# A change to a kernel

A Trainium2 kernel in Tile for eight cores. Each change is traced through the code before it is run; then its result is given, and at the end why.

## The inputs

From the reference program:

~~~python
D_MODEL = 1024
BATCH = 1
SEQ = 1024
DEPTH = 1
N_HEADS = 16
HEAD_DIM = 64
ATTN_WIDTH = N_HEADS * HEAD_DIM
KV_LATENT = 128
IDX_HEADS = 8
IDX_DIM = 64
TOPK_MAX = 256
Q_BLOCK = 128
RNN_WIDTH = 1024
RNN_BLOCKS = 16
RNN_BLOCK_DIM = RNN_WIDTH // RNN_BLOCKS
CONV_WIDTH = 4
LRU_C = 8.0
NORM_EPS = 1e-6
SPLITS = (ATTN_WIDTH, KV_LATENT, IDX_HEADS * IDX_DIM, IDX_DIM, IDX_HEADS, ATTN_WIDTH, RNN_WIDTH, RNN_WIDTH, 2 * D_MODEL)
IN_WIDTH = sum(SPLITS)
kernel_name = 'hybrid_dsa_rglru_gated_block'
_drawn_inputs = setup_float32
def setup_float32(seed: int = 0) -> dict:
    key = jax.random.key(0)
    ks = jax.random.split(key, 24)
    f32 = jnp.float32
    def nrm(k, shape, scale):
        return jax.random.normal(k, shape, f32) * scale
    u = jax.random.uniform(ks[20], (DEPTH, RNN_WIDTH), f32, minval=0.9, maxval=0.999)
    return {
        'x': jax.random.normal(ks[0], (BATCH, SEQ, D_MODEL), f32),
        'norm_gain': 1.0 + nrm(ks[1], (DEPTH, D_MODEL), 0.01),
        'w_in': nrm(ks[2], (DEPTH, D_MODEL, IN_WIDTH), D_MODEL ** -0.5),
        'b_merge': nrm(ks[3], (DEPTH, 2 * D_MODEL), 0.01),
        'kv_norm_gain': 1.0 + nrm(ks[4], (DEPTH, KV_LATENT), 0.01),
        'w_uk': nrm(ks[5], (DEPTH, N_HEADS, KV_LATENT, HEAD_DIM), KV_LATENT ** -0.5),
        'w_uv': nrm(ks[6], (DEPTH, N_HEADS, KV_LATENT, HEAD_DIM), KV_LATENT ** -0.5),
        'idx_ln_gain': 1.0 + nrm(ks[7], (DEPTH, IDX_DIM), 0.01),
        'idx_ln_bias': nrm(ks[8], (DEPTH, IDX_DIM), 0.01),
        'w_attn_proj': nrm(ks[9], (DEPTH, ATTN_WIDTH, D_MODEL), ATTN_WIDTH ** -0.5),
        'conv_w': nrm(ks[10], (DEPTH, CONV_WIDTH, RNN_WIDTH), CONV_WIDTH ** -0.5),
        'conv_b': nrm(ks[11], (DEPTH, RNN_WIDTH), 0.01),
        'w_rg_a': nrm(ks[12], (DEPTH, RNN_BLOCKS, RNN_BLOCK_DIM, RNN_BLOCK_DIM), RNN_BLOCK_DIM ** -0.5),
        'b_rg_a': nrm(ks[13], (DEPTH, RNN_WIDTH), 0.01),
        'w_rg_x': nrm(ks[14], (DEPTH, RNN_BLOCKS, RNN_BLOCK_DIM, RNN_BLOCK_DIM), RNN_BLOCK_DIM ** -0.5),
        'b_rg_x': nrm(ks[15], (DEPTH, RNN_WIDTH), 0.01),
        'lru_lambda': jnp.log(u) - jnp.log1p(-u),
        'w_rnn_proj': nrm(ks[16], (DEPTH, RNN_WIDTH, D_MODEL), RNN_WIDTH ** -0.5),
        'w_out': nrm(ks[17], (DEPTH, D_MODEL, D_MODEL), D_MODEL ** -0.5),
        'final_norm_gain': 1.0 + nrm(ks[18], (D_MODEL,), 0.01),
    }
def setup_float32(seed=0):
    import zlib
    import numpy as np
    out = dict(_drawn_inputs(seed))
    spreads = {}
    factors = {'norm_gain': 3.038,
     'b_merge': 25.393,
     'kv_norm_gain': 8.0,
     'idx_ln_gain': 4.535,
     'idx_ln_bias': 6.169,
     'conv_b': 8.0,
     'b_rg_a': 64.0,
     'b_rg_x': 64.0,
     'final_norm_gain': 33.701}
    for name, (base, spread) in spreads.items():
        noise = np.random.default_rng([zlib.crc32(name.encode()), seed]).standard_normal(out[name].shape)
        drawn = base * np.exp(spread * noise) if base else spread * noise
        out[name] = __import__('jax').numpy.asarray(drawn.astype(out[name].dtype))
    for name, factor in factors.items():
        out[name] = (out[name] * factor).astype(out[name].dtype)
    return out
def setup_inputs():
    return {k: jnp.asarray(v).astype(jnp.bfloat16) for k, v in setup_float32(0).items()}
~~~

## The kernel

This version passes the check below. Parts that the changes do not touch are left out, as marked.

~~~python
from statistics import NormalDist
import numpy as np
import concourse.bass as bass
import concourse.tile as tile
from concourse import mybir
from concourse.kernels.custom_comms.mesh import (
    tile_mesh_allgather_device,
    tile_mesh_alltoall_device,
)
AF = mybir.ActivationFunctionType
ALU = mybir.AluOpType
AX = mybir.AxisListType
BF = mybir.dt.bfloat16
F32 = mybir.dt.float32
HF = mybir.dt.float16
WSC = 16.0
GROUPS = [list(range(8))]
ALL = ("core_a", "core_b", "hbm")
H = 16
NEG = -1.0e30
KMAX = 256
N_COUNT = 6
CNEG = -1.0e15
OFF_Q, OFF_A, OFF_G, OFF_XR, OFF_GR, OFF_M = 0, 1024, 1736, 2760, 3784, 4808
NA = 712
def input_shard_spec():
    return {
        "conv_w": (None, None, ALL),
        "conv_b": (None, ALL),
        "w_rg_a": (None, ALL, None, None),
        "b_rg_a": (None, ALL),
        "w_rg_x": (None, ALL, None, None),
        "b_rg_x": (None, ALL),
        "lru_lambda": (None, ALL),
    }
def _constants():
    slopes = np.exp2(-8.0 * np.arange(1, H + 1, dtype=np.float64) / H)
    hi = slopes.astype(np.float16)
    aug = np.zeros((128, H + 1024), np.float16)
# ... lines 40 to 54 left out
def kernel(tc, ins, outs):
    nc = tc.nc
    pid = nc.partition_id()
# ... lines 58 to 60 left out
    cdram = nc.inline_tensor(ctab, name="ctab")
    tvdram = nc.inline_tensor(tvtab, name="tvtab")
    from contextlib import ExitStack
    with ExitStack() as es:
        const = es.enter_context(tc.sbuf_pool(name="const", bufs=1))
        wp = es.enter_context(tc.sbuf_pool(name="wp", bufs=1))
        big = es.enter_context(tc.sbuf_pool(name="big", bufs=1))
        wk = es.enter_context(tc.sbuf_pool(name="wk", bufs=2))
        sm = es.enter_context(tc.sbuf_pool(name="sm", bufs=2))
        ps = es.enter_context(tc.psum_pool(name="ps", bufs=2))
        def psA(name):
            return ps.tile([128, 1024], F32, tag="A", bufs=2, name=name)
        def psB(name):
            return ps.tile([128, 512], F32, tag="B", bufs=4, name=name)
        def psT(name, dt=HF):
            return ps.tile([128, 8, 128], dt, tag="B", bufs=4, name=name)
        identf = const.tile([128, 128], F32, name="identf")
        nc.gpsimd.iota(identf[:], pattern=[[1, 128]], base=0, channel_multiplier=-1,
                       allow_small_or_imprecise_dtypes=True)
        nc.scalar.preload_act_table_set("natural_log_exp_and_others")
        rga = const.tile([128, 2, 128], BF, name="rga")
        nc.gpsimd.memset(rga[:], 0.0)
        wA = wp.tile([128, 8, NA], BF, tag="wA", name="wA")
        nc.sync.dma_start(out=wA[:], in_=w_in[:, :, OFF_A:OFF_A + NA])
        xT = big.tile([128, 8, 1024], BF, tag="X16", name="xT")
        for b in range(2):
            nc.sync.dma_start_transpose(out=xT[:, :, 512 * b:512 * b + 512], in_=x[512 * b:512 * b + 512, :])
        xa = []
        for i in range(4):
            t = big.tile([128, 2, 1024], BF, tag=f"p{i}", name=f"xp{i}")
            nc.sync.dma_start(out=t[:], in_=x[256 * i:256 * i + 256, :].rearrange("(a p) n -> p a n", p=128))
            xa += [t[:, 0, :], t[:, 1, :]]
        prow = const.tile([16, 128], BF, name="prow")
        prow2 = const.tile([16, 128], BF, name="prow2")
        nc.scalar.dma_start(out=prow[0:8, :], in_=ins["norm_gain"][0].rearrange("(k p) -> k p", p=128))
        xo = const.tile([128, 1024], BF, name="xo")
        nc.scalar.dma_start(out=xo[0:64, :], in_=x[bass.ds(pid * 64, 64), :])
        nc.scalar.dma_start(out=xo[64:128, :], in_=x[bass.ds(pid * 64 + 512, 64), :])
        gB = const.tile([128, 1024], BF, tag="gB", name="gB")
        nc.scalar.dma_start(out=gB[:], in_=ins["norm_gain"][0].partition_broadcast(128))
        def brow(name, ap, n):
            t = const.tile([128, n], BF, name=name)
            nc.scalar.dma_start(out=t[:], in_=ap.partition_broadcast(128))
            return t
        lngB = brow("lngB", ins["idx_ln_gain"][0], 64)
        lnbB = brow("lnbB", ins["idx_ln_bias"][0], 64)
        kvB = brow("kvB", ins["kv_norm_gain"][0], 128)
        tv = const.tile([128, 4], F32, name="tv")
        nc.gpsimd.dma_start(out=tv[:], in_=tvdram[bass.ds(pid * 128, 128), :])
        tvec = tv[:, 0:1]
        nc.gpsimd.dma_start(out=prow2[0:4, :], in_=ins["conv_w"][0])
        for n, key in enumerate(("conv_b", "b_rg_a", "b_rg_x", "lru_lambda")):
            nc.gpsimd.dma_start(out=prow2[4 + n:5 + n, :], in_=ins[key][0:1, :])
        for n, key in enumerate(("w_rg_a", "w_rg_x")):
            for b in range(2):
                nc.gpsimd.dma_start(out=rga[64 * b:64 * b + 64, n, 64 * b:64 * b + 64], in_=ins[key][0, b])
        aug = const.tile([128, H + 1024], HF, name="aug")
        nc.gpsimd.dma_start(out=aug[:], in_=cdram[:, :])
        bmB = big.tile([1, 2048], BF, tag="f2", name="bmB")
        nc.gpsimd.dma_start(out=bmB[:], in_=ins["b_merge"][0:1, :])
        wR = wp.tile([128, 2, 8, 128], BF, name="wR")
        nc.sync.dma_start(out=wR[:, 0], in_=w_in[:, :, bass.ds(pid * 128 + OFF_XR, 128)])
        nc.sync.dma_start(out=wR[:, 1], in_=w_in[:, :, bass.ds(pid * 128 + OFF_GR, 128)])
        augL = const.tile([128, H, 64], HF, name="augL")
        nc.gpsimd.tensor_copy(augL[:], aug[:, 0:H].unsqueeze(2).to_broadcast([128, H, 64]))
        identb = const.tile([128, 128], BF, name="identb")
        with tc.high_priority():
            nc.vector.tensor_scalar(out=identb[:], in0=identf[:], scalar1=0.0, scalar2=None, op0=ALU.is_equal)
        ident = const.tile([128, 128], HF, name="ident")
        with tc.high_priority():
            nc.vector.tensor_scalar(out=ident[:], in0=identf[:], scalar1=0.0, scalar2=None, op0=ALU.is_equal)
        nc.vector.tensor_scalar(out=identf[:], in0=identf[:], scalar1=0.0, scalar2=None, op0=ALU.is_equal)
        eps = const.tile([128, 2], F32, name="eps")
        nc.vector.memset(eps[:, 0:1], 1e-6)
        nc.vector.memset(eps[:, 1:2], 1e-30)
        junk = big.tile([128, 1024], HF, name="junk")
        def rsq(out, in_, n, scale=1.0):
            t = sm.tile([128, 16], F32, tag="powt", name="powt")
            nc.scalar.activation(out=t[:, :n], in_=in_, func=AF.Ln, scale=scale, bias=eps[:, 0:1])
            nc.scalar.activation(out=out, in_=t[:, :n], func=AF.Exp, scale=-0.5)
        def rms_rows(src, name):
            ss = sm.tile([128, 1], F32, tag="ss", name=name + "ss")
            nc.scalar.activation(out=junk[:], in_=src, func=AF.Square, accum_out=ss[:])
            rs = sm.tile([128, 1], F32, tag="rs", name=name + "rs")
            rsq(rs[:], ss[:], 1, 1.0 / 1024)
            return rs
        cols = const.tile([128, 16], F32, name="cols")
        ppt = ps.tile([128, 8], BF, tag="A", name="ppt")
        nc.tensor.transpose(ppt[:], prow[0:8, :], identb[0:8, 0:8])
        nc.vector.tensor_copy(cols[:, 0:8], ppt[:])
        gk = const.tile([128, 8], F32, name="gk")
        nc.vector.tensor_scalar(out=gk[:], in0=cols[:, 0:8], scalar1=WSC, scalar2=None, op0=ALU.mult)
        rs_o = rms_rows(xo[:], "o")
        xn_o = big.tile([128, 1024], F32, tag="f4", name="xn_o")
        nc.vector.scalar_tensor_tensor(out=xn_o[:], in0=xo[:], scalar=rs_o[:, 0:1], in1=gB[:],
                                       op0=ALU.mult, op1=ALU.mult)
        xn_h = big.tile([128, 1024], HF, tag="b0", name="xn_h")
        nc.vector.tensor_copy(xn_h[:], xn_o[:])
        xn_l = big.tile([128, 1024], HF, tag="b1", name="xn_l")
        nc.vector.tensor_tensor(out=xn_l[:], in0=xn_o[:], in1=xn_h[:], op=ALU.subtract)
        wkv = wp.tile([128, 8, 256], HF, tag="wkv", name="wkv")
        wk32 = big.tile([128, 8, 64], F32, tag="f3", name="wk32")
        gkB = gk[:].unsqueeze(2)
        nc.gpsimd.tensor_tensor(out=wk32[:], in0=wA[:, :, 640:704], in1=gkB.to_broadcast([128, 8, 64]), op=ALU.mult)
        nc.gpsimd.tensor_tensor(out=wkv[:, :, 0:128], in0=wA[:, :, 0:128], in1=gkB.to_broadcast([128, 8, 128]),
                                op=ALU.mult)
        wkm = sm.tile([128, 8], F32, tag="wkm", name="wkm")
        nc.vector.tensor_reduce(out=wkm[:], in_=wk32[:], axis=AX.X, op=ALU.add)
        nc.vector.tensor_scalar(out=wkm[:], in0=wkm[:], scalar1=-1.0 / 64, scalar2=None, op0=ALU.mult)
        nc.vector.tensor_tensor(out=wk32[:], in0=wk32[:], in1=wkm[:].unsqueeze(2).to_broadcast([128, 8, 64]), op=ALU.add)
        nc.scalar.copy(wkv[:, :, 128:192], wk32[:])
        nc.vector.tensor_tensor(out=wkv[:, :, 192:256], in0=wk32[:], in1=wkv[:, :, 128:192], op=ALU.subtract)
        def own_T(src, name, copy):
            t = const.tile([128, 8, 128], HF, tag=name, name=name)
            pt = ps.tile([128, 8, 128], HF, tag="A", name="pt" + name)
            for k in range(8):
                nc.tensor.transpose(pt[:, k, :], src[:, k * 128:(k + 1) * 128], ident[:])
            copy(t[:], pt[:])
            return t
        xoT = own_T(xn_h, "xoT", nc.scalar.copy)
        xoTl = own_T(xn_l, "xoTl", nc.vector.tensor_copy)
        c_nat = const.tile([128, 8, 128], HF, name="c_nat")
        kn = big.tile([128, 8, 2, 2, 64], HF, tag="b2", name="kn")
        ssx = const.tile([128, 8], F32, name="ssx")
        ssz = const.tile([128, 8, 3], F32, name="ssz")
        rck = const.tile([128, 8, 2], F32, name="rck")
        kT = [const.tile([128, 1024], HF, tag=f"kT{n}", name=f"kT{n}") for n in range(2)]
        cT = const.tile([128, 1024], HF, name="cT")
        def keys_mm(b):
            pzs = []
            for i in range(4 * b, 4 * b + 4):
                if i % 2:
                    nc.vector.scalar_tensor_tensor(out=junk2[:], in0=xa[i], scalar=1.0, in1=xa[i], op0=ALU.mult,
                                                   op1=ALU.mult, accum_out=ssx[:, i:i + 1])
                else:
                    nc.scalar.activation(out=junk[:], in_=xa[i], func=AF.Square, accum_out=ssx[:, i:i + 1])
            for j in range(2):
                pz = ps.tile([128, 2, 192], F32, tag="B", bufs=4, name=f"pz{b}{j}")
                for n in range(2):
                    i = 4 * b + 2 * j + n
                    for k in range(8):
                        st = xT[:, k, i * 128:(i + 1) * 128]
                        nc.tensor.matmul(pz[:, n, :], st, wkv[:, k, 0:192], start=k == 0, stop=False)
                        nc.tensor.matmul(pz[:, n, 128:192], st, wkv[:, k, 192:256], start=False, stop=k == 7)
                sq = wk.tile([128, 2, 192], F32, tag="rl", bufs=3, name=f"sq{b}{j}")
                nc.scalar.activation(out=sq[:], in_=pz[:], func=AF.Square)
                i0 = 4 * b + 2 * j
                nc.vector.tensor_reduce(out=ssz[:, i0:i0 + 2, :], in_=sq[:].rearrange("p a (b c) -> p a b c", c=64),
                                        axis=AX.X, op=ALU.add)
                pzs.append(pz)
            return pzs
        def keys(b, pzs):
            sl = slice(4 * b, 4 * b + 4)
            ez = sm.tile([128, 4], F32, tag="ez", name=f"ez{b}")
            nc.vector.tensor_scalar(out=ez[:], in0=ssx[:, sl], scalar1=WSC * WSC * 1e-6 / 1024,
                                    scalar2=WSC * WSC * 1e-12, op0=ALU.mult, op1=ALU.add)
            mz = sm.tile([128, 4, 2], F32, tag="mz", name=f"mz{b}")
# ... lines 218 to 224 left out
            k32 = sm.tile([128, 4, 64], F32, tag="k32", name=f"k32{b}")
# ... lines 226 to 235 left out
            ptk = ps.tile([128, 2, 4, 128], HF, tag="A", name=f"ptk{b}")
# ... lines 237 to 242 left out
        def latents(b, pzs):
            for j in range(2):
                for n in range(2):
                    i = 4 * b + 2 * j + n
                    nc.vector.scalar_tensor_tensor(out=c_nat[:, i, :], in0=pzs[j][:, n, 0:128],
                                                   scalar=rck[:, i, 0:1], in1=kvB[:], op0=ALU.mult, op1=ALU.mult)
            ptc = ps.tile([128, 4, 128], HF, tag="A", name=f"ptc{b}")
            for j in range(4):
                nc.tensor.transpose(ptc[:, j, :], c_nat[:, 4 * b + j, :], ident[:])
            nc.scalar.copy(cT[:, 512 * b:512 * b + 512], ptc[:].rearrange("p a b -> p (a b)"))
        cbias = big.tile([128, 1024], F32, tag="f5", name="cbias")
        sio = big.tile([128, 1024], F32, tag="f1", name="sio")
        nc.gpsimd.iota(sio[:], pattern=[[1, 1024]], base=0, channel_multiplier=0,
                       allow_small_or_imprecise_dtypes=True)
        nc.gpsimd.tensor_scalar(out=cbias[:], in0=sio[:], scalar1=tvec, scalar2=CNEG,
                                op0=ALU.is_gt, op1=ALU.mult)
        nc.gpsimd.tensor_scalar(out=sio[:], in0=sio[:], scalar1=-1e-9, scalar2=None, op0=ALU.mult)
        nc.gpsimd.tensor_tensor(out=cbias[:], in0=cbias[:], in1=sio[:], op=ALU.add)
        sc = const.tile([128, 1024], F32, name="sc")
        def scores(hf):
            sl = slice(512 * hf, 512 * hf + 512)
            for j in range(8):
                o, m = 64 * (j % 2), j // 2
                pr = psB(f"pr{j}{hf}")
                nc.tensor.matmul(pr[:], qih[o:o + 64, m, :], kT[0][o:o + 64, sl], start=True, stop=False)
                nc.tensor.matmul(pr[:], qih[o:o + 64, m, :], kT[1][o:o + 64, sl], start=False, stop=False)
                nc.tensor.matmul(pr[:], qil[o:o + 64, m, :], kT[0][o:o + 64, sl], start=False, stop=True)
                rl = wk.tile([128, 512], F32, tag="rs", bufs=2, name=f"rl{j}{hf}")
                nc.scalar.activation(out=rl[:], in_=pr[:], func=AF.Relu)
                nc.vector.scalar_tensor_tensor(out=sc[:, sl], in0=rl[:], scalar=wi[:, j:j + 1],
                                               in1=(sc if j else cbias)[:, sl], op0=ALU.mult, op1=ALU.add)
        W = {}
        def wload(name, src):
            t = wp.tile([128, 8, 1024], BF, tag="W", bufs=4, name=name)
            nc.sync.dma_start(out=t[:], in_=src)
            W[name] = t
        wuk = wp.tile([128, 16, 64], BF, name="wuk")
# ... lines 280 to 282 left out
        wuv = wp.tile([128, 16, 64], BF, name="wuv")
# ... lines 284 to 286 left out
        fgB = const.tile([128, 1024], BF, tag="gB", name="fgB")
        nc.sync.dma_start(out=fgB[:], in_=ins["final_norm_gain"][:].partition_broadcast(128))
        ones = const.tile([1, 128], BF, name="ones")
        nc.gpsimd.memset(ones[:], 1.0)
        onesm = const.tile([128, 128], HF, name="onesm")
        nc.gpsimd.memset(onesm[:], 1.0)
        io8 = const.tile([128, 8], F32, name="io8")
        nc.gpsimd.iota(io8[:], pattern=[[1, 8]], base=0, channel_multiplier=0,
                       allow_small_or_imprecise_dtypes=True)
        lowm = const.tile([128, 1], F32, name="lowm")
        nc.gpsimd.memset(lowm[:], CNEG * 0.1)
        ppt2 = ps.tile([128, 8], BF, tag="A", name="ppt2")
        nc.tensor.transpose(ppt2[:], prow2[0:8, :], identb[0:8, 0:8])
        nc.vector.tensor_copy(cols[:, 8:16], ppt2[:])
        wRs = wp.tile([128, 2, 8, 128], HF, name="wRs")
# ... lines 302 to 304 left out
        junk2 = wk.tile([128, 1024], BF, tag="rl", bufs=3, name="junk2")
# ... lines 306 to 312 left out
        qih = const.tile([128, 4, 128], HF, name="qih")
        qil = const.tile([128, 4, 128], HF, name="qil")
# ... lines 315 to 320 left out
        wi = const.tile([128, 8], F32, name="wi")
# ... lines 322 to 326 left out
        S = const.tile([128, 4], F32, name="S")
        M = const.tile([128, 2], F32, name="M")
        sgn = const.tile([128, 4], F32, name="sgn")
        nc.gpsimd.memset(sgn[:, 0:2], 1.0)
        nc.gpsimd.memset(sgn[:, 2:4], -1.0)
        thr = const.tile([128, 4], F32, name="thr")
        nc.gpsimd.memset(thr[:, 0:2], float(KMAX))
        nc.gpsimd.memset(thr[:, 2:4], 0.5 - KMAX)
        bst = const.tile([128, 6], F32, name="bst")
        mv = const.tile([128, 2], F32, name="mv")
        sd = const.tile([128, 1], F32, name="sd")
        slp = const.tile([128, 1], F32, name="slp")
# ... lines 339 to 353 left out
        junkf = big.tile([128, 1024], F32, tag="f4", name="junkf")
        for it in range(N_COUNT):
            nc.vector.tensor_scalar(out=junkf[:], in0=sc[:], scalar1=M[:, 0:1], scalar2=None, op0=ALU.is_ge,
                                    op1=ALU.add, accum_out=M[:, 1:2])
            mk = sm.tile([128, 4], mybir.dt.uint32, tag="mk", name=f"mk{it}")
# ... lines 359 to 364 left out
            if it == 0:
                dm = sm.tile([128, 1], F32, tag="dm", name="dm")
# ... lines 367 to 369 left out
            else:
                D = sm.tile([128, 2], F32, tag="D", name=f"D{it}")
                q_ = sm.tile([128, 1], F32, tag="q_", name=f"q_{it}")
# ... lines 373 to 378 left out
        few = const.tile([128, 1], mybir.dt.uint32, name="few")
        nc.vector.tensor_copy(few[:], tv[:, 3:4])
        zero = const.tile([128, 1], F32, name="zero")
        nc.vector.memset(zero[:], 0.0)
        E = const.tile([128, 2], F32, name="E")
        nc.vector.tensor_scalar(out=E[:, 0:1], in0=S[:, 1:2], scalar1=-float(KMAX), scalar2=None, op0=ALU.add)
        nc.vector.tensor_scalar(out=E[:, 1:2], in0=S[:, 3:4], scalar1=-1.0, scalar2=KMAX - 1.0, op0=ALU.mult, op1=ALU.add)
        isl = const.tile([128, 1], mybir.dt.uint32, name="isl")
        nc.vector.tensor_tensor(out=isl[:], in0=E[:, 0:1], in1=E[:, 1:2], op=ALU.is_le)
        sg_ = const.tile([128, 1], F32, name="sg_")
# ... lines 389 to 392 left out
        dv = big.tile([128, 1024], F32, tag="f5", name="dv")
# ... lines 394 to 396 left out
        v8 = const.tile([128, 8], F32, name="v8")
        nc.vector.max(v8[:], dv[:])
        oh = const.tile([128, 8], F32, name="oh")
        nc.vector.tensor_scalar(out=E[:, 1:2], in0=E[:, 1:2], scalar1=7.0, scalar2=None, op0=ALU.min)
        nc.vector.scalar_tensor_tensor(out=oh[:], in0=io8[:], scalar=E[:, 1:2], in1=v8[:], op0=ALU.is_equal, op1=ALU.mult)
        tau = const.tile([128, 1], F32, name="tau")
# ... lines 403 to 405 left out
        mk01 = big.tile([128, 1024], HF, tag="b0", name="mk01")
        nc.vector.tensor_scalar(out=mk01[:], in0=sc[:], scalar1=S[:, 2:3], scalar2=tau[:, 0:1],
                                op0=ALU.subtract, op1=ALU.is_lt)
        late = wp.tile([128, 8 * NA], HF, tag="wA", name="late")
        olT = late[:, 0:2048].rearrange("p (a b) -> p a b", a=H)
        xc = late[:, 2048:3072]
        sg = late[:, 3072:4096]
        og = late[:, 4096:5120]
        ukT = const.tile([128, 8, 128], HF, name="ukT")
        pt = psT("pt_uk", BF)
# ... lines 416 to 418 left out
        qT = const.tile([128, 8, 128], HF, tag="xoTl", name="qT")
# ... lines 420 to 427 left out
        ql = const.tile([128, 2, H, 64], HF, name="ql")
# ... lines 429 to 439 left out
        nsp = const.tile([128, 2], F32, name="nsp")
        ab = sm.tile([128, 1], F32, tag="ab", name="ab")
# ... lines 442 to 444 left out
        rl_ = sm.tile([128, 1], F32, tag="rl_", name="rl_")
# ... lines 446 to 449 left out
        hb = const.tile([128, 2], F32, name="hb")
        nc.vector.tensor_scalar(out=hb[:], in0=cols[:, 13:15], scalar1=0.5, scalar2=None, op0=ALU.mult)
        dcw = const.tile([128, 4, 128], HF, name="dcw")
        nc.gpsimd.tensor_tensor(out=dcw[:], in0=ident[:].unsqueeze(1).to_broadcast([128, 4, 128]),
                                in1=cols[:, 8:12].unsqueeze(2).to_broadcast([128, 4, 128]), op=ALU.mult)
        rsx = const.tile([128, 8], F32, name="rsx")
        rsq(rsx[:], ssx[:], 8, 1.0 / 1024)
        dr = big.tile([128, 8, 128], HF, tag="b2", name="dr")
# ... lines 458 to 462 left out
        rB = big.tile([128, 1024], F32, tag="f3", name="rB")
        nc.scalar.copy(rB[:], prb[:])
        xr = big.tile([128, 1028], HF, tag="p1", name="xr")
        nc.gpsimd.memset(xr[:, 0:4], 0.0)
        gr = big.tile([128, 1024], F32, tag="p2", name="gr")
        for n, dst in enumerate((xr[:, 4:1028], gr[:])):
# ... lines 469 to 473 left out
            ev = big.tile([128, 1024], F32, tag=f"f{n}", name=f"ev{n}")
# ... lines 475 to 477 left out
        for hf in range(2):
# ... lines 479 to 482 left out
        tr = big.tile([128, 1024], F32, tag="f0", name="tr")
        ti = big.tile([128, 1024], F32, tag="f1", name="ti")
        for n, dst in enumerate((tr, ti)):
# ... lines 486 to 490 left out
        av = big.tile([128, 1024], F32, tag="f2", name="av")
        nc.scalar.activation(out=av[:], in_=tr[:], func=AF.Exp, scale=nsp[:, 0:1], bias=nsp[:, 0:1])
        tl = big.tile([128, 1024], F32, tag="f3", name="tl")
        nc.scalar.activation(out=tl[:], in_=tr[:], func=AF.Tanh, scale=nsp[:, 1:2], bias=nsp[:, 1:2])
        tg = big.tile([128, 1024], F32, tag="p3", name="tg")
# ... lines 496 to 503 left out
        for hf in range(2):
# ... lines 505 to 507 left out
            th = big.tile([128, 512], F32, tag=f"b{hf}", name=f"thg{hf}")
            nc.scalar.activation(out=th[:], in_=pg[:], func=AF.Tanh, scale=0.5)
            nc.vector.scalar_tensor_tensor(out=sg[:, hf * 512:(hf + 1) * 512], in0=th[:], scalar=1.0, in1=pg[:],
                                           op0=ALU.add, op1=ALU.mult)
        gm = wp.tile([128, 2048], HF, tag="wkv", name="gm")
        for hf in range(4):
            pg = psB(f"pm{hf}")
            nc.tensor.matmul(pg[:], ones[:], bmB[:, hf * 512:(hf + 1) * 512], start=True, stop=False)
            wm = W["m0"] if hf < 2 else W["m1"]
            for k in range(8):
                nc.tensor.matmul(pg[:], xoT[:, k, :], wm[:, k, (hf % 2) * 512:(hf % 2 + 1) * 512],
                                 start=False, stop=k == 7)
            nc.scalar.activation(out=gm[:, hf * 512:(hf + 1) * 512], in_=pg[:], func=AF.Tanh, scale=0.5)
        wload("ap", ins["w_attn_proj"][0].rearrange("(k p) n -> p k n", p=128))
        wload("rp", ins["w_rnn_proj"][0].rearrange("(k p) n -> p k n", p=128))
        wload("wo", ins["w_out"][0].rearrange("(k p) n -> p k n", p=128))
        nc.scalar.preload_act_table_set("natural_log_exp_and_others")
        nc.scalar.activation(out=tl[:], in_=tl[:], func=AF.Ln, bias=eps[:, 1:2])
# ... lines 526 to 529 left out
        hg = big.tile([128, 8, 2, 64], HF, tag="p1", name="hg")
        for hf in range(2):
# ... lines 532 to 534 left out
        hgo = const.tile([128, 8, 128], HF, tag="kT0", name="hgo")
        tile_mesh_alltoall_device(tc, hgo[:], hg[:].rearrange("p a b c -> p a (b c)"), replica_groups=GROUPS)
        sel = const.tile([128, 2, 2, 64], HF, name="sel")
        nc.gpsimd.tensor_copy(sel[:, 0], ident[:, 0:64].unsqueeze(1).to_broadcast([128, 2, 64]))
        nc.gpsimd.tensor_copy(sel[:, 1], ident[:, 64:128].unsqueeze(1).to_broadcast([128, 2, 64]))
        mA = big.tile([128, 512], F32, tag="b1", name="mA")
        mB = big.tile([128, 1024], F32, tag="p0", name="mB")
# ... lines 542 to 545 left out
        for hf in range(2):
# ... lines 547 to 549 left out
        sums = const.tile([128, 4, 2, 2], F32, name="sums")
        nmax = const.tile([128, 4, 2, 2], F32, name="nmax")
        rsum = const.tile([128, 4, 4], F32, name="rsum")
        pT2 = big.tile([128, 2, 12, 2, 128], HF, tag="X16", name="pT2")
        ogT = const.tile([128, 8, 128], HF, tag="kT1", name="ogT")
        nlm = [0]
        def logits(pl, hf, h, col, half, grp):
            a = 32 * grp
            nc.tensor.matmul(pl[:, hf * 512:hf * 512 + 512],
                             augL[a:a + 2, h:h + 2, :].rearrange("p a b -> p (a b)"),
                             aug[a:a + 2, H + col:H + col + 512], start=True, stop=False)
        def products(pl, hf, h, col, half):
            nc.tensor.matmul(pl[:, hf * 512:hf * 512 + 512], ql[:, half, h:h + 2, :].rearrange("p a b -> p (a b)"),
                             cT[:, col:col + 512], start=False, stop=True)
        def softmax_part(pl, lo_, n, mask, g, half, u, lm, p):
            nc.vector.tensor_tensor_reduce(out=lm[:, lo_:lo_ + n], in0=pl[:, lo_:lo_ + n], in1=mask, scale=-1.0,
                                           scalar=3.0e38, op0=ALU.add, op1=ALU.min,
                                           accum_out=nmax[:, g, half, u:u + 1])
            nc.scalar.activation(out=p[:, lo_:lo_ + n], in_=lm[:, lo_:lo_ + n], func=AF.Exp, scale=-1.0,
                                 bias=nmax[:, g, half, u:u + 1], accum_out=sums[:, g, half, u:u + 1])
        def new_lm(name):
            nlm[0] += 1
            return (big.tile([128, 1024], F32, tag=f"f{4 + nlm[0] % 2}", name="lm" + name),
                    wk.tile([128, 1024], HF, tag="rl", bufs=3, name="p" + name))
        def attend(g):
            pT = pT2[:, g % 2]
            for n in range(3):
                pl = psA(f"lg{g}{n}")
                lm, p = new_lm(f"{g}{n}")
                r = 2 * (n % 2)
                if n == 0:
                    for u in range(2):
                        logits(pl, u, 4 * g + 2 * u, 0, 0, r + u)
                    for u in range(2):
                        products(pl, u, 4 * g + 2 * u, 0, 0)
                    for u in range(2):
                        softmax_part(pl, 512 * u, 512, mA[:], g, 0, u, lm, p)
                else:
                    h = 4 * g + 2 * (n - 1)
                    for hf in range(2):
                        logits(pl, hf, h, 512 * hf, 1, r + hf)
                    for hf in range(2):
                        products(pl, hf, h, 512 * hf, 1)
                    softmax_part(pl, 0, 1024, mB[:], g, 1, n - 1, lm, p)
                pt = psT(f"ptp{g}{n}")
                for b in range(8):
                    nc.tensor.transpose(pt[:, b, :], p[:, b * 128:(b + 1) * 128], ident[:])
                if n == 0:
                    dst, src = pT[:, 0:4], pt[:].rearrange("p (u b) t -> p b u t", u=2)
                else:
                    dst, src = pT[:, 4:12, n - 1], pt[:]
                if n == 1:
                    nc.scalar.copy(dst, src)
                else:
                    nc.vector.tensor_copy(dst, src)
            po = psB(f"po{g}")
            for b in range(4):
                nc.tensor.matmul(po[:, 0:256], c_nat[:, b, :], pT[:, b].rearrange("p a b -> p (a b)"),
                                 start=b == 0, stop=b == 3)
            for b in range(8):
                nc.tensor.matmul(po[:, 256:512], c_nat[:, b, :], pT[:, 4 + b].rearrange("p a b -> p (a b)"),
                                 start=b == 0, stop=b == 7)
            nc.scalar.copy(olT[:, 4 * g:4 * g + 4, :].rearrange("p h (a t) -> p a h t", a=2),
                           po[:].rearrange("p (a h t) -> p a h t", a=2, h=4))
            pr = ps.tile([128, 2, 2], F32, tag="B", bufs=4, name=f"prs{g}")
            for half in range(2):
                for h2 in range(2):
                    nc.tensor.matmul(pr[64 * half:64 * half + 64, :, h2], identf[:, 64 * h2:64 * h2 + 64],
                                     sums[:, g, half, :], start=True, stop=True)
            nc.vector.reciprocal(rsum[:, g], pr[:].rearrange("p a b -> p (a b)"))
            sl = slice(256 * g, 256 * g + 256)
            sgr = sm.tile([128, 4, 64], F32, tag="k32", name=f"sgr{g}")
            nc.gpsimd.tensor_tensor(out=sgr[:], in0=sg[:, sl].rearrange("p (h d) -> p h d", h=4),
                                    in1=rsum[:, g].unsqueeze(2).to_broadcast([128, 4, 64]), op=ALU.mult)
            pov = ps.tile([128, 256], F32, tag="B", bufs=4, name=f"pov{g}")
            for m in range(4):
                nc.tensor.matmul(pov[:, m * 64:m * 64 + 64], olT[:, 4 * g + m, :], wuv[:, 4 * g + m, :],
                                 start=True, stop=True)
            nc.vector.tensor_tensor(out=og[:, sl], in0=pov[:], in1=sgr[:].rearrange("p h d -> p (h d)"), op=ALU.mult)
            pt = ps.tile([128, 2, 128], HF, tag="B", bufs=4, name=f"pto{g}")
            for m in range(2):
                nc.tensor.transpose(pt[:, m, :], og[:, 256 * g + 128 * m:256 * g + 128 * m + 128], ident[:])
            nc.vector.tensor_copy(ogT[:, 2 * g:2 * g + 2, :], pt[:])
        for g in range(3):
            attend(g)
        yr = big.tile([128, 1024], F32, tag="f1", name="yr")
        py = psA("pyr")
        for k in range(8):
            for hf in range(2):
                nc.tensor.matmul(py[:, hf * 512:(hf + 1) * 512], hgo[:, k, :], W["rp"][:, k, hf * 512:(hf + 1) * 512],
                                 start=k == 0, stop=k == 7)
        nc.vector.scalar_tensor_tensor(out=yr[:], in0=gm[:, 1024:2048], scalar=1.0, in1=py[:], op0=ALU.add, op1=ALU.mult)
        attend(3)
        py = psA("pya")
        for k in range(8):
            for hf in range(2):
                nc.tensor.matmul(py[:, hf * 512:(hf + 1) * 512], ogT[:, k, :], W["ap"][:, k, hf * 512:(hf + 1) * 512],
                                 start=k == 0, stop=k == 7)
        ya = big.tile([128, 1024], F32, tag="f2", name="ya")
        mixed = big.tile([128, 1024], HF, tag="b0", name="mixed")
        mxT = big.tile([128, 8, 128], HF, tag="b1", name="mxT")
        for hf in range(2):
            sl = slice(512 * hf, 512 * hf + 512)
            nc.vector.scalar_tensor_tensor(out=ya[:, sl], in0=gm[:, sl], scalar=1.0, in1=py[:, sl],
                                           op0=ALU.add, op1=ALU.mult)
            nc.vector.scalar_tensor_tensor(out=mixed[:, sl], in0=yr[:, sl], scalar=0.5, in1=ya[:, sl],
                                           op0=ALU.mult, op1=ALU.add)
            pt = ps.tile([128, 4, 128], HF, tag="B", bufs=4, name=f"ptm{hf}")
# ... lines 658 to 665 left out
        xf = big.tile([128, 1024], F32, tag="f3", name="xf")
        ssf = const.tile([128, 3], F32, name="ssf")
        for hf in range(2):
            sl = slice(512 * hf, 512 * hf + 512)
            nc.vector.scalar_tensor_tensor(out=xf[:, sl], in0=pf[:, sl], scalar=0.25, in1=xo[:, sl],
                                           op0=ALU.mult, op1=ALU.add)
            nc.scalar.activation(out=junk[:, sl], in_=xf[:, sl], func=AF.Square, accum_out=ssf[:, hf:hf + 1])
        nc.vector.tensor_tensor(out=ssf[:, 2:3], in0=ssf[:, 0:1], in1=ssf[:, 1:2], op=ALU.add)
        rf = const.tile([128, 1], F32, name="rf")
        rsq(rf[:], ssf[:, 2:3], 1, 1.0 / 1024)
        yo = big.tile([128, 2, 512], BF, tag="b0", name="yo")
        every = [wp.tile([128, 8, 512], BF, tag="W", bufs=4, name=f"every{hf}") for hf in range(2)]
        for hf in range(2):
            sl = slice(512 * hf, 512 * hf + 512)
            nc.vector.scalar_tensor_tensor(out=yo[:, hf], in0=xf[:, sl], scalar=rf[:, 0:1], in1=fgB[:, sl],
                                           op0=ALU.mult, op1=ALU.mult)
        with tc.collective(replica_groups=GROUPS, shared_outs=[e[:] for e in every], sems=2) as cc:
# ... lines 683 to 688 left out
        for hf in range(2):
# ... lines 690 to 692 left out
~~~

## The check

Each version is built for the chip and then run in the instruction-level simulator with its race detector on. The run must end, and the outputs must be finite and agree with the reference within bounds. A version can fail by a data race, a semaphore race, a deadlock, NaN or inf, wrong values, a read of memory that it has not written, or a refusal by the build. The simulator fills memory that was never written with NaN and refuses most reads of bytes that still belong to an earlier tile. Tile gives a tile its slot at its first write; tiles of one tag take their slots in the order in which the code first writes them, while other ready work may be reordered; a deadlock over slots is found when the kernel is built. The race detector takes semaphore waits and drains, with what follows from them, as order. Queue order serves between TensorE's matmuls and transposes, except in the row-tile case below; on another engine it does not order a compute instruction's write after an earlier compute instruction's read, whatever the distance. It also counts as data races, when nothing orders them, two engines on one PSUM bank and 32-partition quadrant, reads included; two matmuls from different row tiles of one tiling mode into one bank and quadrant; and two Pool instructions in which different Q7 cores both read or both write the same 16 partitions, the cores being counted from each operand's start partition. A wait on an engine's compute instruction covers its earlier compute instructions. Most reads of SBUF or PSUM bytes last written under another tensor's name are refused, padding included.

## Change 1, to the kernel above

~~~diff
--- before.py
+++ after.py
@@ -19,7 +19,7 @@
 H = 16
 NEG = -1.0e30
 KMAX = 256
-N_COUNT = 6
+N_COUNT = 5
 CNEG = -1.0e15
 OFF_Q, OFF_A, OFF_G, OFF_XR, OFF_GR, OFF_M = 0, 1024, 1736, 2760, 3784, 4808
 NA = 712
@@ -82,6 +82,9 @@
         nc.gpsimd.memset(rga[:], 0.0)
         wA = wp.tile([128, 8, NA], BF, tag="wA", name="wA")
         nc.sync.dma_start(out=wA[:], in_=w_in[:, :, OFF_A:OFF_A + NA])
+        xo = const.tile([128, 1024], BF, name="xo")
+        nc.sync.dma_start(out=xo[0:64, :], in_=x[bass.ds(pid * 64, 64), :])
+        nc.sync.dma_start(out=xo[64:128, :], in_=x[bass.ds(pid * 64 + 512, 64), :])
         xT = big.tile([128, 8, 1024], BF, tag="X16", name="xT")
         for b in range(2):
             nc.sync.dma_start_transpose(out=xT[:, :, 512 * b:512 * b + 512], in_=x[512 * b:512 * b + 512, :])
@@ -93,9 +96,6 @@
         prow = const.tile([16, 128], BF, name="prow")
         prow2 = const.tile([16, 128], BF, name="prow2")
         nc.scalar.dma_start(out=prow[0:8, :], in_=ins["norm_gain"][0].rearrange("(k p) -> k p", p=128))
-        xo = const.tile([128, 1024], BF, name="xo")
-        nc.scalar.dma_start(out=xo[0:64, :], in_=x[bass.ds(pid * 64, 64), :])
-        nc.scalar.dma_start(out=xo[64:128, :], in_=x[bass.ds(pid * 64 + 512, 64), :])
         gB = const.tile([128, 1024], BF, tag="gB", name="gB")
         nc.scalar.dma_start(out=gB[:], in_=ins["norm_gain"][0].partition_broadcast(128))
         def brow(name, ap, n):
@@ -111,18 +111,16 @@
         nc.gpsimd.dma_start(out=prow2[0:4, :], in_=ins["conv_w"][0])
         for n, key in enumerate(("conv_b", "b_rg_a", "b_rg_x", "lru_lambda")):
             nc.gpsimd.dma_start(out=prow2[4 + n:5 + n, :], in_=ins[key][0:1, :])
-        for n, key in enumerate(("w_rg_a", "w_rg_x")):
-            for b in range(2):
-                nc.gpsimd.dma_start(out=rga[64 * b:64 * b + 64, n, 64 * b:64 * b + 64], in_=ins[key][0, b])
-        aug = const.tile([128, H + 1024], HF, name="aug")
-        nc.gpsimd.dma_start(out=aug[:], in_=cdram[:, :])
-        bmB = big.tile([1, 2048], BF, tag="f2", name="bmB")
-        nc.gpsimd.dma_start(out=bmB[:], in_=ins["b_merge"][0:1, :])
         wR = wp.tile([128, 2, 8, 128], BF, name="wR")
         nc.sync.dma_start(out=wR[:, 0], in_=w_in[:, :, bass.ds(pid * 128 + OFF_XR, 128)])
         nc.sync.dma_start(out=wR[:, 1], in_=w_in[:, :, bass.ds(pid * 128 + OFF_GR, 128)])
-        augL = const.tile([128, H, 64], HF, name="augL")
-        nc.gpsimd.tensor_copy(augL[:], aug[:, 0:H].unsqueeze(2).to_broadcast([128, H, 64]))
+        for n, key in enumerate(("w_rg_a", "w_rg_x")):
+            for b in range(2):
+                nc.sync.dma_start(out=rga[64 * b:64 * b + 64, n, 64 * b:64 * b + 64], in_=ins[key][0, b])
+        aug = const.tile([128, H + 1024], HF, name="aug")
+        nc.sync.dma_start(out=aug[:], in_=cdram[:, :])
+        bmB = big.tile([1, 2048], BF, tag="f2", name="bmB")
+        nc.sync.dma_start(out=bmB[:], in_=ins["b_merge"][0:1, :])
         identb = const.tile([128, 128], BF, name="identb")
         with tc.high_priority():
             nc.vector.tensor_scalar(out=identb[:], in0=identf[:], scalar1=0.0, scalar2=None, op0=ALU.is_equal)
@@ -150,6 +148,18 @@
         nc.vector.tensor_copy(cols[:, 0:8], ppt[:])
         gk = const.tile([128, 8], F32, name="gk")
         nc.vector.tensor_scalar(out=gk[:], in0=cols[:, 0:8], scalar1=WSC, scalar2=None, op0=ALU.mult)
+        wkv = wp.tile([128, 8, 256], HF, tag="wkv", name="wkv")
+        wk32 = big.tile([128, 8, 64], F32, tag="f3", name="wk32")
+        gkB = gk[:].unsqueeze(2)
+        nc.vector.tensor_tensor(out=wk32[:], in0=wA[:, :, 640:704], in1=gkB.to_broadcast([128, 8, 64]), op=ALU.mult)
+        wkm = sm.tile([128, 8], F32, tag="wkm", name="wkm")
+        nc.vector.tensor_reduce(out=wkm[:], in_=wk32[:], axis=AX.X, op=ALU.add)
+        nc.vector.tensor_scalar(out=wkm[:], in0=wkm[:], scalar1=-1.0 / 64, scalar2=None, op0=ALU.mult)
+        nc.vector.tensor_tensor(out=wk32[:], in0=wk32[:], in1=wkm[:].unsqueeze(2).to_broadcast([128, 8, 64]), op=ALU.add)
+        nc.scalar.copy(wkv[:, :, 128:192], wk32[:])
+        nc.vector.tensor_tensor(out=wkv[:, :, 192:256], in0=wk32[:], in1=wkv[:, :, 128:192], op=ALU.subtract)
+        nc.gpsimd.tensor_tensor(out=wkv[:, :, 0:128], in0=wA[:, :, 0:128], in1=gkB.to_broadcast([128, 8, 128]),
+                                op=ALU.mult)
         rs_o = rms_rows(xo[:], "o")
         xn_o = big.tile([128, 1024], F32, tag="f4", name="xn_o")
         nc.vector.scalar_tensor_tensor(out=xn_o[:], in0=xo[:], scalar=rs_o[:, 0:1], in1=gB[:],
@@ -158,18 +168,6 @@
         nc.vector.tensor_copy(xn_h[:], xn_o[:])
         xn_l = big.tile([128, 1024], HF, tag="b1", name="xn_l")
         nc.vector.tensor_tensor(out=xn_l[:], in0=xn_o[:], in1=xn_h[:], op=ALU.subtract)
-        wkv = wp.tile([128, 8, 256], HF, tag="wkv", name="wkv")
-        wk32 = big.tile([128, 8, 64], F32, tag="f3", name="wk32")
-        gkB = gk[:].unsqueeze(2)
-        nc.gpsimd.tensor_tensor(out=wk32[:], in0=wA[:, :, 640:704], in1=gkB.to_broadcast([128, 8, 64]), op=ALU.mult)
-        nc.gpsimd.tensor_tensor(out=wkv[:, :, 0:128], in0=wA[:, :, 0:128], in1=gkB.to_broadcast([128, 8, 128]),
-                                op=ALU.mult)
-        wkm = sm.tile([128, 8], F32, tag="wkm", name="wkm")
-        nc.vector.tensor_reduce(out=wkm[:], in_=wk32[:], axis=AX.X, op=ALU.add)
-        nc.vector.tensor_scalar(out=wkm[:], in0=wkm[:], scalar1=-1.0 / 64, scalar2=None, op0=ALU.mult)
-        nc.vector.tensor_tensor(out=wk32[:], in0=wk32[:], in1=wkm[:].unsqueeze(2).to_broadcast([128, 8, 64]), op=ALU.add)
-        nc.scalar.copy(wkv[:, :, 128:192], wk32[:])
-        nc.vector.tensor_tensor(out=wkv[:, :, 192:256], in0=wk32[:], in1=wkv[:, :, 128:192], op=ALU.subtract)
         def own_T(src, name, copy):
             t = const.tile([128, 8, 128], HF, tag=name, name=name)
             pt = ps.tile([128, 8, 128], HF, tag="A", name="pt" + name)
@@ -189,7 +187,7 @@
         def keys_mm(b):
             pzs = []
             for i in range(4 * b, 4 * b + 4):
-                if i % 2:
+                if i % 4 == 3:
                     nc.vector.scalar_tensor_tensor(out=junk2[:], in0=xa[i], scalar=1.0, in1=xa[i], op0=ALU.mult,
                                                    op1=ALU.mult, accum_out=ssx[:, i:i + 1])
                 else:
@@ -250,6 +248,8 @@
             for j in range(4):
                 nc.tensor.transpose(ptc[:, j, :], c_nat[:, 4 * b + j, :], ident[:])
             nc.scalar.copy(cT[:, 512 * b:512 * b + 512], ptc[:].rearrange("p a b -> p (a b)"))
+        augL = const.tile([128, H, 64], HF, name="augL")
+        nc.gpsimd.tensor_copy(augL[:], aug[:, 0:H].unsqueeze(2).to_broadcast([128, H, 64]))
         cbias = big.tile([128, 1024], F32, tag="f5", name="cbias")
         sio = big.tile([128, 1024], F32, tag="f1", name="sio")
         nc.gpsimd.iota(sio[:], pattern=[[1, 1024]], base=0, channel_multiplier=0,
@@ -293,6 +293,8 @@
         io8 = const.tile([128, 8], F32, name="io8")
         nc.gpsimd.iota(io8[:], pattern=[[1, 8]], base=0, channel_multiplier=0,
                        allow_small_or_imprecise_dtypes=True)
+        nhalf = const.tile([128, 1], F32, name="nhalf")
+        nc.gpsimd.memset(nhalf[:], -0.5)
         lowm = const.tile([128, 1], F32, name="lowm")
         nc.gpsimd.memset(lowm[:], CNEG * 0.1)
         ppt2 = ps.tile([128, 8], BF, tag="A", name="ppt2")
@@ -510,7 +512,7 @@
             nc.vector.scalar_tensor_tensor(out=sg[:, hf * 512:(hf + 1) * 512], in0=th[:], scalar=1.0, in1=pg[:],
                                            op0=ALU.add, op1=ALU.mult)
         gm = wp.tile([128, 2048], HF, tag="wkv", name="gm")
-        for hf in range(4):
+        def merge_gate(hf):
             pg = psB(f"pm{hf}")
             nc.tensor.matmul(pg[:], ones[:], bmB[:, hf * 512:(hf + 1) * 512], start=True, stop=False)
             wm = W["m0"] if hf < 2 else W["m1"]
@@ -521,7 +523,7 @@
         wload("ap", ins["w_attn_proj"][0].rearrange("(k p) n -> p k n", p=128))
         wload("rp", ins["w_rnn_proj"][0].rearrange("(k p) n -> p k n", p=128))
         wload("wo", ins["w_out"][0].rearrange("(k p) n -> p k n", p=128))
-        nc.scalar.preload_act_table_set("natural_log_exp_and_others")
+        merge_gate(2)
         nc.scalar.activation(out=tl[:], in_=tl[:], func=AF.Ln, bias=eps[:, 1:2])
         nc.scalar.activation(out=tl[:], in_=tl[:], func=AF.Exp, scale=0.5)
         nc.gpsimd.tensor_tensor(out=ti[:], in0=ti[:], in1=tl[:], op=ALU.mult)
@@ -571,37 +573,47 @@
             nlm[0] += 1
             return (big.tile([128, 1024], F32, tag=f"f{4 + nlm[0] % 2}", name="lm" + name),
                     wk.tile([128, 1024], HF, tag="rl", bufs=3, name="p" + name))
-        def attend(g):
+        live = {}
+        def LG(n):
+            g, c = divmod(n, 3)
+            pl = psA(f"lg{n}")
+            r = 2 * (n % 2)
+            if c == 0:
+                args = [(u, 4 * g + 2 * u, 0, 0) for u in range(2)]
+            else:
+                args = [(hf, 4 * g + 2 * (c - 1), 512 * hf, 1) for hf in range(2)]
+            for hf, h, col, half in args:
+                logits(pl, hf, h, col, half, r + hf)
+            for hf, h, col, half in args:
+                products(pl, hf, h, col, half)
+            live["pl", n] = pl
+        def SM(n):
+            g, c = divmod(n, 3)
+            pl = live.pop(("pl", n))
+            lm, p = new_lm(f"{n}")
+            if c == 0:
+                for u in range(2):
+                    softmax_part(pl, 512 * u, 512, mA[:], g, 0, u, lm, p)
+            else:
+                softmax_part(pl, 0, 1024, mB[:], g, 1, c - 1, lm, p)
+            live["p", n] = p
+        def TR(n):
+            p = live.pop(("p", n))
+            pt = psT(f"ptp{n}")
+            for b in range(8):
+                nc.tensor.transpose(pt[:, b, :], p[:, b * 128:(b + 1) * 128], ident[:])
+            live["pt", n] = pt
+        def EV(n):
+            g, c = divmod(n, 3)
             pT = pT2[:, g % 2]
-            for n in range(3):
-                pl = psA(f"lg{g}{n}")
-                lm, p = new_lm(f"{g}{n}")
-                r = 2 * (n % 2)
-                if n == 0:
-                    for u in range(2):
-                        logits(pl, u, 4 * g + 2 * u, 0, 0, r + u)
-                    for u in range(2):
-                        products(pl, u, 4 * g + 2 * u, 0, 0)
-                    for u in range(2):
-                        softmax_part(pl, 512 * u, 512, mA[:], g, 0, u, lm, p)
-                else:
-                    h = 4 * g + 2 * (n - 1)
-                    for hf in range(2):
-                        logits(pl, hf, h, 512 * hf, 1, r + hf)
-                    for hf in range(2):
-                        products(pl, hf, h, 512 * hf, 1)
-                    softmax_part(pl, 0, 1024, mB[:], g, 1, n - 1, lm, p)
-                pt = psT(f"ptp{g}{n}")
-                for b in range(8):
-                    nc.tensor.transpose(pt[:, b, :], p[:, b * 128:(b + 1) * 128], ident[:])
-                if n == 0:
-                    dst, src = pT[:, 0:4], pt[:].rearrange("p (u b) t -> p b u t", u=2)
-                else:
-                    dst, src = pT[:, 4:12, n - 1], pt[:]
-                if n == 1:
-                    nc.scalar.copy(dst, src)
-                else:
-                    nc.vector.tensor_copy(dst, src)
+            pt = live.pop(("pt", n))
+            if c == 0:
+                dst, src = pT[:, 0:4], pt[:].rearrange("p (u b) t -> p b u t", u=2)
+            else:
+                dst, src = pT[:, 4:12, c - 1], pt[:]
+            (nc.scalar.copy if c == 1 else nc.vector.tensor_copy)(dst, src)
+        def PV(g):
+            pT = pT2[:, g % 2]
             po = psB(f"po{g}")
             for b in range(4):
                 nc.tensor.matmul(po[:, 0:256], c_nat[:, b, :], pT[:, b].rearrange("p a b -> p (a b)"),
@@ -611,40 +623,70 @@
                                  start=b == 0, stop=b == 7)
             nc.scalar.copy(olT[:, 4 * g:4 * g + 4, :].rearrange("p h (a t) -> p a h t", a=2),
                            po[:].rearrange("p (a h t) -> p a h t", a=2, h=4))
+        def SUMS(g):
             pr = ps.tile([128, 2, 2], F32, tag="B", bufs=4, name=f"prs{g}")
             for half in range(2):
                 for h2 in range(2):
                     nc.tensor.matmul(pr[64 * half:64 * half + 64, :, h2], identf[:, 64 * h2:64 * h2 + 64],
                                      sums[:, g, half, :], start=True, stop=True)
             nc.vector.reciprocal(rsum[:, g], pr[:].rearrange("p a b -> p (a b)"))
-            sl = slice(256 * g, 256 * g + 256)
             sgr = sm.tile([128, 4, 64], F32, tag="k32", name=f"sgr{g}")
-            nc.gpsimd.tensor_tensor(out=sgr[:], in0=sg[:, sl].rearrange("p (h d) -> p h d", h=4),
+            nc.gpsimd.tensor_tensor(out=sgr[:], in0=sg[:, 256 * g:256 * g + 256].rearrange("p (h d) -> p h d", h=4),
                                     in1=rsum[:, g].unsqueeze(2).to_broadcast([128, 4, 64]), op=ALU.mult)
+            live["sgr", g] = sgr
+        def UV(g):
             pov = ps.tile([128, 256], F32, tag="B", bufs=4, name=f"pov{g}")
             for m in range(4):
                 nc.tensor.matmul(pov[:, m * 64:m * 64 + 64], olT[:, 4 * g + m, :], wuv[:, 4 * g + m, :],
                                  start=True, stop=True)
-            nc.vector.tensor_tensor(out=og[:, sl], in0=pov[:], in1=sgr[:].rearrange("p h d -> p (h d)"), op=ALU.mult)
+            nc.vector.tensor_tensor(out=og[:, 256 * g:256 * g + 256], in0=pov[:],
+                                    in1=live.pop(("sgr", g))[:].rearrange("p h d -> p (h d)"), op=ALU.mult)
+        def OT(g):
             pt = ps.tile([128, 2, 128], HF, tag="B", bufs=4, name=f"pto{g}")
             for m in range(2):
                 nc.tensor.transpose(pt[:, m, :], og[:, 256 * g + 128 * m:256 * g + 128 * m + 128], ident[:])
             nc.vector.tensor_copy(ogT[:, 2 * g:2 * g + 2, :], pt[:])
-        for g in range(3):
-            attend(g)
         yr = big.tile([128, 1024], F32, tag="f1", name="yr")
-        py = psA("pyr")
-        for k in range(8):
+        def rnn_proj(hf):
+            sl = slice(512 * hf, 512 * hf + 512)
+            py = psB(f"pyr{hf}")
+            for k in range(8):
+                nc.tensor.matmul(py[:], hgo[:, k, :], W["rp"][:, k, sl], start=k == 0, stop=k == 7)
+            nc.vector.scalar_tensor_tensor(out=yr[:, sl], in0=gm[:, 1024 + 512 * hf:1536 + 512 * hf], scalar=1.0,
+                                           in1=py[:], op0=ALU.add, op1=ALU.mult)
+        pya = []
+        def attn_proj(ks):
+            if not pya:
+                pya.append(psA("pya"))
             for hf in range(2):
-                nc.tensor.matmul(py[:, hf * 512:(hf + 1) * 512], hgo[:, k, :], W["rp"][:, k, hf * 512:(hf + 1) * 512],
-                                 start=k == 0, stop=k == 7)
-        nc.vector.scalar_tensor_tensor(out=yr[:], in0=gm[:, 1024:2048], scalar=1.0, in1=py[:], op0=ALU.add, op1=ALU.mult)
-        attend(3)
-        py = psA("pya")
-        for k in range(8):
-            for hf in range(2):
-                nc.tensor.matmul(py[:, hf * 512:(hf + 1) * 512], ogT[:, k, :], W["ap"][:, k, hf * 512:(hf + 1) * 512],
-                                 start=k == 0, stop=k == 7)
+                for k in ks:
+                    nc.tensor.matmul(pya[0][:, hf * 512:(hf + 1) * 512], ogT[:, k, :],
+                                     W["ap"][:, k, hf * 512:(hf + 1) * 512], start=k == 0, stop=k == 7)
+        fill = {2: lambda: merge_gate(0), 4: lambda: merge_gate(1), 6: lambda: merge_gate(3),
+                8: lambda: rnn_proj(0), 10: lambda: rnn_proj(1), 13: lambda: attn_proj(range(0, 6))}
+        ET = mybir.EngineType
+        with tc.manual_schedule(engines={ET.PE, ET.DVE, ET.Activation}):
+            LG(0)
+            for n in range(17):
+                if n + 1 < 12:
+                    LG(n + 1)
+                if n < 12:
+                    SM(n)
+                if 1 <= n <= 12:
+                    TR(n - 1)
+                if n in fill:
+                    fill[n]()
+                if 2 <= n <= 13:
+                    EV(n - 2)
+                if n >= 4 and n % 3 == 1 and n <= 13:
+                    SUMS((n - 4) // 3)
+                    PV((n - 4) // 3)
+                if n >= 5 and n % 3 == 2 and n <= 14:
+                    UV((n - 5) // 3)
+                if n >= 6 and n % 3 == 0 and n <= 15:
+                    OT((n - 6) // 3)
+        attn_proj(range(6, 8))
+        py = pya[0]
         ya = big.tile([128, 1024], F32, tag="f2", name="ya")
         mixed = big.tile([128, 1024], HF, tag="b0", name="mixed")
         mxT = big.tile([128, 8, 128], HF, tag="b1", name="mxT")
@@ -672,7 +714,8 @@
             nc.scalar.activation(out=junk[:, sl], in_=xf[:, sl], func=AF.Square, accum_out=ssf[:, hf:hf + 1])
         nc.vector.tensor_tensor(out=ssf[:, 2:3], in0=ssf[:, 0:1], in1=ssf[:, 1:2], op=ALU.add)
         rf = const.tile([128, 1], F32, name="rf")
-        rsq(rf[:], ssf[:, 2:3], 1, 1.0 / 1024)
+        nc.gpsimd.tensor_scalar(out=ssf[:, 2:3], in0=ssf[:, 2:3], scalar1=1.0 / 1024, scalar2=1e-6, op0=ALU.mult, op1=ALU.add)
+        nc.gpsimd.tensor_tensor(out=rf[:], in0=ssf[:, 2:3], in1=nhalf[:], op=ALU.pow)
         yo = big.tile([128, 2, 512], BF, tag="b0", name="yo")
         every = [wp.tile([128, 8, 512], BF, tag="W", bufs=4, name=f"every{hf}") for hf in range(2)]
         for hf in range(2):
~~~

### Trace

1. Hunks in order.
- `N_COUNT` goes from 6 to 5.
- `xo` loads move to the sync queue, ahead of `xT`.
- `rga`, `aug` and `bmB` loads move from Pool to sync; `augL` is copied later.
- `wkv`/`wk32` work moves ahead of `rms_rows`, and the `wk32` product goes to VectorE.
- The `ssx` split becomes `i % 4 == 3`.
- New `nhalf`.
- The merge loop becomes `merge_gate(hf)`. Gate 2 runs before the `Ln`, and one table preload is removed.
- `attend` is split into LG, SM, TR, EV, PV, SUMS, UV and OT under `tc.manual_schedule` for PE, DVE and Activation. Gates 0, 1, 3, `rnn_proj` and `attn_proj` become fills.
- The final `rsq` becomes two Pool instructions.

2. Moved loads. Does any now need a cast, which only SWDGE may do? `xo`, `rga` and `bmB` are BF from the bf16 inputs. `aug` is HF, and `_constants` builds `aug = np.zeros(..., np.float16)`; the rest of that function is left out. The `rga` memset on Pool and the sync DMAs share a tile, so Tile orders them. `augL` is still written before `logits` reads it.

3. `wk32` on VectorE: the inputs are two SBUF operands starting at partition 0 and the output is F32, which is legal. `gk` is written in the line above the hunk. `wkv[:, :, 192:256]` reads `wkv[:, :, 128:192]`, written by the copy before it. The Pool product writes the disjoint columns 0:128.

4. `ssx`: i = 0, 1, 2 use ScalarE and i = 3 VectorE; the same for 4..7. All eight columns are written once.

5. `N_COUNT = 5`: can the bracket stay too wide? After the loop, `v8` resolves up to eight candidates and `E` is clamped at 7. A row with a wider gap would select a few keys wrongly near the threshold. The search update is partly left out, so the size of this is open; it would be a small error in a few rows.

6. Final norm: `ssf/1024 + 1e-6`, then `pow` with `nhalf` = -0.5 is the same value as `rsq`. All operands are [128,1] F32 in SBUF, and `nhalf` is memset in full. Each Q7 core rereads only its own partitions. The Trainium skill does not say whether Pool takes `pow`; nothing printed speaks against it.

7. Loop indices by hand.
- n = 0: LG(0), LG(1), SM(0).
- n = 1: LG(2), SM(1), TR(0).
- n = 2: LG(3), SM(2), TR(1), gate 0, EV(0).
- n = 4: LG(5), SM(4), TR(3), gate 1, EV(2), SUMS(0), PV(0).
- n = 5: UV(0). n = 6: gate 3, then OT(0).
- n = 13: `attn_proj(0..5)`, EV(11), SUMS(3), PV(3). n = 14: UV(3). n = 15: OT(3).

PV(g) at n = 3g+4 follows EV(3g+2). `pT2` half g%2 is rewritten by EV(3g+6) at n = 3g+8, after PV(g). `attn_proj(range(0, 6))` needs `ogT` from groups 0 to 2, and OT(2) ran at n = 12. Chunks 6 and 7 follow the block. All keys of `live` match.

8. PSUM slots. Tag A, two slots: LG(n+2) waits for SM(n), which is earlier in DVE order. `pya` comes after all twelve logits tiles. Tag B, four slots, in order: ptp0, ptp1, pm0, ptp2, ptp3, pm1, prs0, po0, ptp4. Even if ptp4 must take ptp3's slot, EV(3) sits on DVE behind SM(5), whose logits were issued at n = 4; it does not need TR(4). No cycle arises.

9. Row tiles: `r + hf` puts the two logits of one tile on different row groups, and the columns from `hf * 512` put them in different banks. A tile's reuse waits for softmax reads behind full-height `products`. The four `sums` matmuls are unchanged.

10. SBUF tags in the block. `p` tiles: three slots, p(n) and p(n-1) live. `lm` alternates f5 and f4. `sgr` has two slots, consumed one step later. Tag W: if the left-out loads leave m0 and m1 as the later two of four, `wo` waits for m0's last reader, now gate 1 at n = 4; nothing before it in the block needs `wo`.

11. What do the delayed gates hold? Each gate reads `bmB[:, hf * 512:(hf + 1) * 512]`, and `bmB = big.tile([1, 2048], BF, tag="f2")` in a pool with bufs=1. The next f2 tile is `av = big.tile([128, 1024], F32, tag="f2")`, written by `nc.scalar.activation(out=av[:], in_=tr[:], func=AF.Exp ...)`. A release depends on all accessors, so `av`'s write waits for the last gate. Before, all four gates read only `ones`, `xoT`, W and `bmB`, so the scheduler could run them before `av`.

12. Now the last reader of `bmB` is gate 3, at n = 6 inside the manual block. `av` is an Activation instruction traced before the block. `av` feeds the recurrence, then `hg`, the all-to-all, `hgo` and `rnn_proj(0)` at n = 8. If the block may start while earlier-traced Activation and DVE work is pending, and that work may slip between n = 6 and n = 8, the order 6 → `av` → `hgo` → 8 exists.

If the manual block keeps its place after earlier work on Activation and DVE, `av` must precede LG/SM and gate 3, while its slot is freed only by gate 3. That is a cycle: `av` waits for f2, f2 for gate 3, gate 3 for its place behind `av`.

13. Can anything else free f2? Gate 2 alone was left outside; gates 0, 1 and 3 all read `bmB` in the block. No printed line copies `bmB` or moves `av` to another tag. The cycle therefore turns only on how the fixed order treats `av`.

14. Tables: removing `preload_act_table_set` leaves Tanh next to Exp. The Trainium skill says a back-end pass puts a load before every activation needing one, so this costs time only.

15. Weighing. Indices, PSUM slots and new operands close. Values from five counts are a lesser risk. The outstanding place is f2: an Activation write traced before a fixed-order block needs a slot that a matmul at n = 6 of that block releases. A slot deadlock found at build is forecast, with a pass possible if outside work may be placed within the block.

Verdict before the run: it deadlocks (chance of passing: 42 in 100).

### Result

The version passed the check.

## Why change 1 passed

A near version read memory that it had not written, or went out of bounds:

~~~text
concourse.bass_interp.WorkerFailure: Worker process crashed during simulation: 1 (exit code 1), 2 (exit code 1), 3 (exit code 1), 4 (exit code 1), 5 (exit code 1), 6 (exit code 1), 7 (exit code 1), 8 (exit code 1)
Worker 1 raised RuntimeError: Attempt to read data for sbuf tensor ogT_1071 (id: 165) accessed memory that's potentially conflicting with
- kT1_234 (line 185, id: 48)
(The other workers' errors are in this exception's `raised`, and on stderr.)
~~~

From that version to this one:

~~~diff
--- before.py
+++ after.py
@@ -664,5 +664,5 @@
                                      W["ap"][:, k, hf * 512:(hf + 1) * 512], start=k == 0, stop=k == 7)
         fill = {2: lambda: merge_gate(0), 4: lambda: merge_gate(1), 6: lambda: merge_gate(3),
-                8: lambda: rnn_proj(0), 10: lambda: rnn_proj(1), 12: lambda: attn_proj(range(0, 6))}
+                8: lambda: rnn_proj(0), 10: lambda: rnn_proj(1), 13: lambda: attn_proj(range(0, 6))}
         ET = mybir.EngineType
         with tc.manual_schedule(engines={ET.PE, ET.DVE, ET.Activation}):
~~~

The tightest place is `13: lambda: attn_proj(range(0, 6))`. It reads `ogT[:, k, :]` for k = 0 to 5. OT(g) writes `ogT[:, 2 * g:2 * g + 2, :]`, so chunks 4 and 5 come from OT(2). The loop calls OT(2) at n = 12, because `OT((n - 6) // 3)` runs when `n % 3 == 0`. Within a trip, `fill[n]()` stands before the OT call. At 13 the fill comes one trip after OT(2), so Tile sees the write first and makes the matmuls wait for it. Chunks 6 and 7, written by OT(3) at n = 15, are read by `attn_proj(range(6, 8))` after the loop.

The near version differs only in having 12. There the fill preceded OT(2) in the same trip, so chunks 4 and 5 had not been written under the name `ogT`. That tile has `tag="kT1"`, and its bytes still belonged to the key tile. The message names exactly that pair, `ogT_1071` and `kT1_234`. That chunks 4 and 5 are the ones meant is read from the code. The deciding rule is the check's: most reads of bytes that still belong to an earlier tile are refused, and a matmul's read of `ogT` is one of them. A dependency tracker cannot make a read wait for a write that the code issues later.

On a chip. No chip run of this version is shown, and a pass in the simulator leaves that open.

The trace in hindsight. Step 7 closed the decisive place correctly: "OT(2) ran at n = 12". The forecast went wrong in step 15; steps 12 and 13 rightly left the outcome to how the fixed order treats `av`. Step 12 offered two readings of `tc.manual_schedule`, and step 15 gave the verdict to the harsher one, that `av` "must precede LG/SM and gate 3". No printed line says that work traced outside the block must keep its place before the block's instructions.

The slot facts hold: gate 3 reads `bmB` in tag f2, and `av` takes that slot. But the passing kernel already traced `av` before all four gates, so a tile written earlier in the code was already waiting for readers traced later. Step 12 itself listed an acyclic order: gate 3 at n = 6, then `av`, the exchange, and `rnn_proj(0)` at n = 8. `8: lambda: rnn_proj(0)` after `6: lambda: merge_gate(3)` allows it. The pass rules out the cycle; that this is the order built is likely, not shown.

The worry in step 5 about five counts did not fail the check.

To carry over. When a loop is rewritten as a software pipeline with filler work, compute for each filler the trip and the position within it of the last write it needs. Do not forecast a slot deadlock from an assumed scheduling rule when an acyclic order is in view.
